# A change to a kernel

A Trainium2 kernel in raw Bass. Each change is traced through the code before it is run; then its result is given, and at the end why.

## The inputs

From the reference program:

~~~python
D_MODEL = 1024
BATCH = 1
SEQ = 1024
DEPTH = 1
DEC_BATCH = 8
DEC_SEQ = 1
PAST_LEN = 8192
PAGE_SIZE = 128
CONV_WIDTH = 3
CONV_A_WIDTH = D_MODEL // 2
SSM_WIDTH = D_MODEL // 2
SSM_GROUP = 16
SSM_GROUPS = SSM_WIDTH // SSM_GROUP
SSM_STATE = 64
D_FF = 2816
PLE_DIM = 256
NORM_EPS = 1e-6
DT_MIN = 1e-3
DT_MAX = 1e-1
IN_PROJ_WIDTH = 3 * CONV_A_WIDTH + SSM_WIDTH + 2 * D_MODEL
SPLITS = (CONV_A_WIDTH, 2 * CONV_A_WIDTH, 3 * CONV_A_WIDTH,
          3 * CONV_A_WIDTH + SSM_WIDTH, 3 * CONV_A_WIDTH + SSM_WIDTH + D_MODEL)
kernel_name = "hybrid_shortconv_s5_convffn_step"
~~~

The reference program's inputs, by name, type and shape:

~~~text
x_prompt: float32 [1, 1024, 1024]
x_sample: float32 [8, 1, 1024]
p_prompt: float32 [1, 1, 1024, 256]
p_sample: float32 [1, 8, 1, 256]
state_conv_a: float32 [1, 8, 2, 512]
state_ssm_re: float32 [1, 8, 32, 64]
state_ssm_im: float32 [1, 8, 32, 64]
state_ffn_conv: float32 [1, 8, 2, 2816]
norm_mix: float32 [1, 1024]
w_in: float32 [1, 1024, 4096]
conv_a_w: float32 [1, 3, 512]
conv_a_b: float32 [1, 512]
w_out_a: float32 [1, 512, 1024]
log_dt: float32 [1, 32]
lam_re: float32 [1, 32, 64]
lam_im: float32 [1, 32, 64]
b_re: float32 [1, 32, 64, 16]
b_im: float32 [1, 32, 64, 16]
c_re: float32 [1, 32, 16, 64]
c_im: float32 [1, 32, 16, 64]
d_skip: float32 [1, 512]
w_glu_a: float32 [1, 512, 1024]
w_glu_b: float32 [1, 512, 1024]
w_o: float32 [1, 1024, 1024]
norm_ffn: float32 [1, 1024]
w_up: float32 [1, 1024, 5632]
ffn_conv_w: float32 [1, 3, 2816]
ffn_conv_b: float32 [1, 2816]
w_down: float32 [1, 2816, 1024]
norm_ple: float32 [1, 1024]
w_ple_gate: float32 [1, 1024, 1024]
w_ple: float32 [1, 256, 1024]
norm_final: float32 [1024]
~~~

## The kernel

This version passes the check below. Parts that the changes do not touch are left out, as marked.

~~~python
import math
from contextlib import ExitStack
import concourse.bass as bass
from concourse import mybir
F32 = mybir.dt.float32
F32R = mybir.dt.float32r
I32 = mybir.dt.int32
ALU = mybir.AluOpType
ACT = mybir.ActivationFunctionType
P = 128
D = 1024
SEQ = 1024
# ... lines 13 to 16 left out
DT = D // P
CA = D // 2
CT = CA // P
FF = 2816
FT = FF // P
# ... lines 22 to 29 left out
HG = 16
NS = 64
CH = 8
NC = SEQ // CH
NBLK = NC // CH
# ... lines 35 to 53 left out
N_P5, G_P5 = 56, 48
NO = 2 * DT
N_P7, G_P7 = N_P5 + NO, G_P5 + NO
HT = T // 2
H0 = 256
ACC0 = 2 * DT - 1
KH = DT // 2
# ... lines 61 to 64 left out
KD = FT // 2
ND = 7 * KD
# ... lines 67 to 91 left out
def _stage_count(g, i=None, per_trip=0):
    if g % 2 == 0 or g < G_P4:
        n, each = 16 * (g // 2 + 1), 16
    elif g < G_P5:
        n, each = 16 * (G_P4 // 2) + 32 * ((g - G_P4) // 2 + 1), 32
    else:
        n, each = 16 * (G_P4 // 2) + 32 * DT + 16 * ((g - G_P5) // 2 + 1), 16
# ... lines 99 to 112 left out
def decoder_step(nc, a, out):
    ctx = ExitStack()
    with ctx:
# ... lines 116 to 136 left out
        OUTT = [at(f"OUTT{i}", [P, D], unit(16) + 4096 * i) for i in range(NOUT)]
# ... lines 138 to 141 left out
        XN = at("XN", [P, DT, D], B0)
# ... lines 143 to 153 left out
        PHW = at("PHW", [P, 2 * D], unit(4), F32R)
        PLW = at("PLW", [P, 2 * D], unit(6), F32R)
        PST = at("PST", [P, DT, PLE], unit(8))
        DST = at("DST", [P, 2, D], unit(10))
        PSTG = at("PSTG", [P, T], unit(15))
# ... lines 159 to 164 left out
        GA16 = at("GA16", [P, 32, HT], unit(16))
        GA = [[GA16[:, x, :] for x in (11, 13, 15, 12, 14, *range(16, 28, 2))],
              [GA16[:, x, :] for x in (*range(0, 12, 2), *range(1, 11, 2))],
              [GA16[:, x, :] for x in (28, 30, *range(17, 33, 2))] + [GA0[:, 0, :]],
# ... lines 169 to 202 left out
        WST = at("WST", [P, 2, D], W0)
        WH = at("WH", [P, 2 * D], W0 + 8192, F32R)
        WL = at("WL", [P, 2 * D], W0 + 16384, F32R)
# ... lines 206 to 212 left out
        TA = at("TA", [P, T], T0)
        TBf = at("TB", [P, T], T0 + TB4)
        TC = at("TC", [P, T], T0 + 2 * TB4)
        SQ = (TC, TA, TBf)
        XS = at("XS", [NB, D], T0)
# ... lines 218 to 237 left out
        uscr = nc.dram_tensor("uscr", [CA, T], F32, kind="Internal").ap()
# ... lines 239 to 242 left out
        tscr = nc.dram_tensor("tscr", [KD, P, 4, 512], F32, kind="Internal").ap()
# ... lines 244 to 313 left out
        s_gs = sem("s_gs")
        s_pwh = sem("s_pwh")
        s_pwl = sem("s_pwl")
# ... lines 317 to 324 left out
        s_xcd = sem("s_xcd")
# ... lines 326 to 328 left out
        s_wu = [sem(f"s_wu{r}") for r in range(4)]
# ... lines 330 to 332 left out
        s_up = sem("s_up")
        s_ua = sem("s_ua")
        s_ud = sem("s_ud")
        s_ga = [sem(f"s_ga{c}") for c in range(2)]
# ... lines 337 to 377 left out
        HCOLS = (slice(0, H0), slice(H0, HT))
# ... lines 379 to 392 left out
        def xc(i, lo, k):
            t = k + KH * lo
            if i in (X_A11, X_S3, X_A12, X_S2):
                return x_half(XCB[16 if i in (X_A11, X_S3) else 24], t, 0 if i in (X_A11, X_A12) else 1)
            return XCB[{X_S1: 0, X_A22: 4, X_S4: 32}[i]][:, t * HT:(t + 1) * HT]
        def x_raw(i, k):
            if i == X_S3:
                return S3T[:, (k + 2) % KH, :]
            m, h = {X_A11: (k, 0), X_S2: (k, 0), X_S1: (k, 1), X_A12: (k + KH, 0), X_A22: (k + KH, 1), X_S4: (k + KH, 0)}[i]
            return x_half(XT, m, h)
        def w_raw(s):
# ... lines 404 to 410 stand in the diff
        def dn_s1(k):
            return 4 * KH + 2 * k + 1
        def dn_s2(k):
            return 4 * KH + 2 * k + 2
        def dn_s3(k):
            return 4 * KH + 2 * KD + k + 1
        def dn_s4(k):
            return 4 * KH + 3 * KD + k + 1
        def first_raw(ab, kh):
            return WU0[:, ab, KH * kh:KH * (kh + 1), :].rearrange("p k n -> p (k n)")
        def up_raw(f, idx):
            if f == 0:
                return first_raw(*((0, 0), (1, 0), (0, 1), (1, 1), (0, 0), (0, 1), (1, 1))[idx])
            raw = {0: (0, 0), 2: (0, 1), 6: (1, 1)}.get(idx)
# ... lines 425 to 427 left out
        def step_done(eng, s):
            i, k = divmod(s, KD)
            if k == KD - 1:
                eng.wait_ge(s_dp, 4 * (i + 1))
            else:
                eng.wait_ge(s_dn, (KD - 1) * i + k + 1)
# ... lines 434 to 439 left out
        LAST_COLS = [slice(UCOL[c], UCOL[c + 1]) for c in range(NCH)]
# ... lines 441 to 444 left out
        def power_rows(eng, link, o, v, js, n, tmp, sign, between=()):
            nj = len(js)
            js = slice(js[0], js[-1] + 1)
# ... lines 448 to 452 left out
            add, sub = (ALU.add, ALU.subtract) if sign > 0 else (ALU.subtract, ALU.add)
# ... lines 454 to 464 left out
        def _(sp):
# ... lines 466 to 474 left out
            def load(slot, src, tiles=DT, off=0):
                dst = WST[:, slot, off * P:(off + tiles) * P].rearrange("p (k n) -> p k n", n=P)
                sp.dma_start(dst, src).then_inc(s_stage[slot], 16)
# ... lines 478 to 515 left out
            def load_u(q, U):
                src = uscr[q * P:(q + 1) * P, :].rearrange("(g h) t -> h g t", h=HG)
                for r in range(CH):
                    i = CH - 1 - r
                    sp.dma_start(U[r * HG:(r + 1) * HG, :, NB:NB + NC], src[:, :, i * NC:(i + 1) * NC]).then_inc(s_ul[q], 16)
                sp.dma_start(U[0:HG, :, 0:NB], src[:, :, SEQ:T]).then_inc(s_ul[q], 16)
                sp.dma_start(U[P - HG:P, :, NB + NC:UW], src[:, :, SEQ:T]).then_inc(s_ul[q], 16)
# ... lines 523 to 609 left out
            def wo_load(n):
                sp.wait_ge(s_wl, G_P5 + n - 1)
# ... lines 612 to 615 left out
            def up_load(f):
                if f >= 2:
                    sp.wait_ge(s_wlu, 7 * (f - 1))
                for ab in range(2):
                    sp.dma_start(WU[:, f % 2, ab] if f else WU0[:, ab], tiles_of(wup, f + ab * FT)).then_inc(s_wu[f % 2], 16)
            def p_store(m):
                sp.wait_ge(s_pe, m + 1)
                src = PSTG if m % 2 == 0 else (TA if m == 1 else TC)
                sp.dma_start(pscr[m], src[:, :]).then_inc(s_pp[2 if m == 1 else m % 2], 16)
            def g_store(f):
                sp.wait_ge(s_g, f + 1)
                sp.dma_start(gscr[f], TC[:, :]).then_inc(s_gs, 16)
            def t_load(k):
                b = k % 2
                if k < 2:
                    sp.wait_ge(s_xcd, 7 * KH)
                else:
                    sp.wait_ge(s_tst, 16 * (k - 1))
                for kh in range(2):
                    sp.dma_start(TP[b][:, 2 * kh:2 * kh + 2, :].rearrange("p a n -> p (a n)"), wdn[:, k + kh * KD, :]).then_inc(s_td[b], 16)
            def t_store(k):
                sp.wait_ge(s_tp, 4 * (k + 1))
                sp.dma_start(tscr[k], TP[k % 2][:, :, :]).then_inc(s_tst, 16)
            wo_load(0)
            sp.wait_ge(s_po, N_P5 - 2)
# ... lines 641 to 645 left out
            sp.dma_start(DST[:, :, :], wpl).then_inc(s_p, 16)
            for n in range(1, NO):
                if n + 1 < NO:
                    wo_load(n + 1)
                if n >= 2:
                    sp.wait_ge(s_ev, N_P5 + n - 1)
                    x2_store(n - 2)
                    xr_load(n)
                if n == 3:
                    sp.wait_ge(s_tl, DT + 1)
                    up_load(0)
            sp.wait_ge(s_ev, N_P5 + NO - 1)
            x2_store(NO - 2)
            sp.wait_ge(s_ev, N_P5 + NO)
            x2_store(NO - 1)
            sp.wait_ge(s_po, N_P5 + NO)
            up_load(1)
# ... lines 663 to 676 stand in the diff
                    sp.wait_ge(s_wlu, 7 * (FT - 1 + q // 2))
                else:
                    sp.wait_ge(s_wlu, NU + 2 * (q - 4) + 2)
                for s in range(2 * q, min(2 * q + 2, ND)):
                    i, k = divmod(s, KD)
                    if i == D_P6 and k < 2:
# ... lines 683 to 689 stand in the diff
                if count:
                    sp.wait_ge(s_xr[0], 16 * (DT + count))
                m, h = KH if b in (A12, A22) else 0, 1 if b in (A21, A22) else 0
                dst = XT[:, m * T:(m + KH) * T].rearrange("p (m t) -> p m t", t=T)[:, :, h * HT:(h + 1) * HT]
                sp.dma_start(dst, x2scr[m:m + KH, :, h * HT:(h + 1) * HT].rearrange("m p t -> p m t")).then_inc(s_xr[0], 16)
# ... lines 695 to 709 stand in the diff
            w_load(5)
            w_load(6)
            sp.wait_ge(s_up, 7 * FT)
            x_load(A11, 0)
            g_store(FT - 1)
            sp.wait_ge(s_gs, 16 * FT)
            g_load(GA16[:, 9:10, :], FT - 1, 1, 0, s_ga[1])
            for q in range(7, (ND + 1) // 2):
                w_load(q)
                if q == 8:
                    sp.wait_ge(s_gb, 48)
                    g_load(GA0[:, 1:12, :], KD, KD, 1, s_gb)
                    g_load(GA16[:, 28:31:2, :], 0, 2, 1, s_gb)
                    g_load(GA16[:, 17:32:2, :], 2, 8, 1, s_gb)
                    g_load(GA0[:, 0:1, :], KD - 1, 1, 1, s_gb)
                if q in (11, 14, 17):
                    x_load({11: A12, 14: A22, 17: A21}[q], (q - 8) // 3)
            sp.wait_ge(s_wlu, NU + ND)
# ... lines 728 to 765 left out
        def _(pool):
# ... lines 767 to 773 left out
            def lo(g, slot, tiles=DT):
                pool.wait_ge(s_wh, g + 1)
                w = slice(slot * D, slot * D + tiles * P)
                nc.gpsimd.tensor_tensor(WL[:, w], WST[:, slot, 0:tiles * P], WH[:, w].bitcast(F32),
                                        ALU.subtract).then_inc(s_wl, 1)
            def add_squares(n):
                h, m = divmod(n, DT)
                u = slice(h * HT, (h + 1) * HT)
# ... lines 782 to 789 left out
            for g in range(4):
                lo(g, g % 2)
# ... lines 792 to 794 left out
            lo(4, 0)
            lo(5, 1)
            lo(6, 0)
            pool.wait_ge(s_mf, M_AP[1] + 1)
            clear_u(1)
            for g in range(7, 10):
                lo(g, g % 2)
            pool.wait_ge(s_md, M_IN(CT))
            nc.gpsimd.memset(TO[:, :, :], 0.0).then_inc(s_z, 1)
            for g in range(10, G_P3 + 1):
                lo(g, g % 2)
            with pool.Fori(0, DT) as m:
                lo(m * 2 + (G_P3 + 1), 1, CT)
                lo(m * 2 + (G_P3 + 2), 0)
            with pool.Fori(0, DT) as m:
                lo(m * 2 + (G_P4 + 1), 1)
# ... lines 811 to 819 stand in the diff
                tp = TP[k % 2]
                pool.wait_ge(s_td[k % 2], 32 * (k // 2 + 1))
                if j:
                    pool.wait_ge(s_tp, 4 * k + j)
# ... lines 824 to 830 stand in the diff
            lo(G_P7, 0)
            lo(G_P7 + 1, 1)
            lo(G_P7 + 2, 0)
            for m in range(1, DT - 2):
                lo(G_P7 + m + 2, m % 2)
        @block.scalar
        def _(act):
            own = _Steps(act, s_ac)
            copy = lambda o, i, f=ACT.Copy, **k: nc.scalar.activation(o, i, f, **k)
            def hi(g, slot, n_first, tiles=DT, i=None, per_trip=0):
                act.wait_ge(s_stage[slot], _stage_count(g, i, per_trip))
                if n_first is not None:
                    act.wait_ge(s_po, n_first)
                copy(WH[:, slot * D:slot * D + tiles * P], WST[:, slot, 0:tiles * P]).then_inc(s_wh, 1)
# ... lines 845 to 847 left out
            for k in range(len(XSTEPS) - 1):
                t0, t1 = XSTEPS[k:k + 2]
                src = a["x_prompt"][0, t0 * P:t1 * P, :].rearrange("(t p) d -> p t d", p=P)
                act.dma_start(XN[:, t0:t1, :], src).then_inc(s_x[k], 16)
# ... lines 852 to 877 left out
            hi(0, 0, None)
# ... lines 879 to 882 left out
            hi(1, 1, None)
# ... lines 884 to 893 left out
            copy(SSQ[:, 1, 0:DT + 1], SSQ[:, 0, 0:DT + 1], ACT.Sqrt, bias=EP[:, :], scale=1.0 / D).then_inc(s_xs, 1)
            hi(2, 0, N_U + 1)
            hi(3, 1, N_U + 2)
# ... lines 897 to 903 left out
            def conv_hi(q, part):
                g = 3 * q + part
                hi(G_P2 + g + 2, g % 2, N_P2 + g + 1)
# ... lines 907 to 921 left out
            hi(4, 0, N_U + 3)
            evict_misc(M_CB, CB[:, :, :], bank(M_CB)[:, 0:(CT + FT) * 16].rearrange("p (t n) -> p t n", n=16))
            store_u(2)
            hi(5, 1, N_P2)
# ... lines 926 to 985 left out
            hi(G_P3 + 1, 1, N_P3, CT)
            va_hi(3)
            def tiles_p3(i):
                for j in range(2):
# ... lines 990 to 994 left out
                    hi(g + 2, 0, i * 4 + (n + 1), DT, i, 4)
# ... lines 996 to 1001 left out
                    if j == 0 or not isinstance(i, int) or i == 0:
                        hi(g + 3, 1, i * 4 + (n + 2), CT, i, 4)
# ... lines 1004 to 1018 left out
            with act.Fori(0, 4) as i:
                for j in range(2):
                    n, g = N_P4 + 3 * j, G_P4 + 2 * j
                    hi(g + 1, 1, i * 6 + n, DT, i, 4)
                    hi(g + 2, 0, i * 6 + (n + 1), DT, i, 4)
# ... lines 1024 to 1028 left out
                    act.wait_ge(s_tf, i * 2 + (j + 2))
                    copy(tile(TH, i * 2 + j), TA[:, :]).then_inc(s_th, 1)
            def p_hi(k):
                act.wait_ge(s_md, M_PT + k + 1)
                if k < 4:
                    kk, h = divmod(k, 2)
                    copy(PH[:, kk * T + 512 * h:kk * T + 512 * (h + 1)], bank(M_PT + k)[:, :]).then_inc(s_ph, 1)
                else:
                    copy(PH[:, :].rearrange("p (k t) -> p k t", t=T)[:, :, SEQ:T],
                         bank(M_PT + k)[:, 0:2 * NB].rearrange("p (k t) -> p k t", t=NB)).then_inc(s_ph, 1)
            def x_hi(i, k):
                copy(xc(i, 0, k), x_raw(i, k)).then_inc(s_xch, 1)
# ... lines 1041 to 1047 stand in the diff
                    act.wait_ge(s_wu[f % 2], 32 * (f // 2 + 1))
                else:
                    act.wait_ge(s_ts, 4 * f + ({1: 1, 3: 3, 4: 2, 5: 4} if f else {4: 1, 1: 2, 3: 3, 5: 4})[idx])
                copy(WR[:, idx, 0, :], up_raw(f, idx)).then_inc(s_whu, 1)
            def token_sqrt(h):
                w = 10 * h
                o = SSQ[:, 0, 5 * h:5 * h + 4]
# ... lines 1055 to 1064 stand in the diff
                copy(TC[:, h * HT:(h + 1) * HT], x_half(XT, m, h), ACT.Square).then_inc(s_sq, 1)
# ... lines 1066 to 1072 stand in the diff
                        up_hi(0, idx)
                if n == DT:
                    token_sqrt(0)
                if n == DT + 1:
                    for idx in UP0[3:7]:
                        up_hi(0, idx)
                if n in (DT + 3, DT + 4):
                    for k in range(KH):
                        j = KH * (n - DT - 3) + k
                        act.wait_ge(s_nx, j + 1)
                        x_hi(X_HI[n - DT - 3], k)
            def p_evict(m):
                dst = PSTG if m % 2 == 0 else (TA if m == 1 else TC)
                act.wait_ge(s_pq, m + 1)
                if m == 0:
                    act.wait_ge(s_ev, N_P5 + NO)
# ... lines 1089 to 1095 left out
            def first_copy(f):
                act.wait_ge(s_up, 7 * f + 1)
# ... lines 1098 to 1102 left out
            def first_quarter(f):
                act.wait_ge(s_up, 7 * f + 3)
                if f:
                    act.wait_ge(s_fc, f)
                else:
                    act.wait_ge(s_xcd, 3 * KH)
                copy(TA[:, 0:HT], up_slot(0)).then_inc(s_ua, 1)
            def conv_tap(f):
                act.wait_ge(s_ud, 5 * f + 4)
                if f:
                    act.wait_ge(s_g, f)
                else:
                    act.wait_ge(s_xcd, 3 * KH)
                act.wait_ge(s_ua, 2 * f + 2)
                copy(TBf[:, :], TA[:, :], ACT.Identity, scale=KV[:, f + K_FW + 2 * FT:f + K_FW + 2 * FT + 1],
                     bias=KV[:, f + K_FB:f + K_FB + 1]).then_inc(s_fb, 1)
                copy(LAST[:, f + CT, :], TA[:, SEQ - 2:T])
            def gelu(f):
                act.wait_ge(s_fc, f + 1)
                copy(TBf[:, :], TBf[:, :], ACT.Gelu_apprx_tanh).then_inc(s_ge, 1)
            def dn_hi(s):
                if s < NW:
# ... lines 1125 to 1131 stand in the diff
                if s >= NA:
                    step_done(act, s - NA)
                elif s == NA - 1:
                    act.wait_ge(s_ud, 5 * FT)
                elif s:
                    act.wait_ge(s_up, 7 * (FT - 1) + 6)
                if i == D_P2:
                    act.wait_ge(s_ga[k // (KD - 1)], 32 if k < KD - 1 else 16)
                elif i == D_P1:
                    act.wait_ge(s_gb, 48)
                elif i == D_P4:
                    act.wait_ge(s_gb, 112)
# ... lines 1144 to 1154 left out
                p_evict(m)
            for k in range(KH):
                act.wait_ge(s_sx, 2 * KH + k + 1)
                x_hi(X_S2, k)
            p_evict(7)
            for k in range(KH):
                x_hi(X_S1, k)
            first_copy(0)
            for k in range(KH):
                x_hi(X_A22, k)
            up_hi(1, 0)
            act.wait_ge(s_xcd, 5 * KH)
# ... lines 1167 to 1174 stand in the diff
                if f:
                    first_copy(f)
                    gelu(f - 1)
                    nxt(0)
                    nxt(1)
                    first_quarter(f)
                    nxt(2)
                nxt(3)
                nxt(4)
                if f == FT - 1:
                    dn_ahi(0)
                nxt(5)
# ... lines 1187 to 1193 left out
            def y_hi(m, h0, h1):
                u = slice(m * T + h0 * HT, m * T + h1 * HT)
                copy(YH[:, u], XT[:, u], scale=KV[:, K_PLE + m:K_PLE + m + 1]).then_inc(s_xh, 1)
            def y_square(n, m, h0, h1):
                act.wait_ge(s_acc, ACC0 + n)
                u = slice(h0 * HT, h1 * HT)
# ... lines 1200 to 1202 left out
            for s in range(4, ND):
                dn_ahi(s)
                if s + 3 < ND:
                    dn_hi(s + 3)
                if s >= 6 * KD + 2 and early:
                    if len(early) == 8:
                        act.wait_ge(s_ud, 5 * FT + 24)
                        act.wait_ge(s_xcd, 7 * KH + 6 * KD)
# ... lines 1211 to 1215 left out
            hi(G_P7, 0, None)
            hi(G_P7 + 1, 1, None)
# ... lines 1218 to 1232 left out
            copy(SSQ[:, 0, 0:DT], PS[:, b, 0:DT], ACT.Sqrt, bias=EP[:, :], scale=1.0 / D)
            copy(SSQ[0:NB, 0, DT:DT + 1], PS[0:NB, b, DT:DT + 1], ACT.Sqrt, bias=EP[0:NB, :], scale=1.0 / D).then_inc(s_rt, 1)
            hi(G_P7 + 2, 0, N_P7 + 1)
# ... lines 1236 to 1253 left out
            def token_roots(g):
                act.wait_ge(s_sm, g + 1)
                for t in range(3 * g, 3 * g + 3):
                    if t in (3 * g, DT):
                        k = min(3, DT - t) if t < DT else 1
                        w = P if t < DT else NB
                        last = copy(RT[0:w, 0, t:t + k], PS[0:w, sums_bank(g), 400 + t:400 + t + k], ACT.Sqrt,
                                    bias=EP[0:w, :], scale=1.0 / D)
# ... lines 1262 to 1271 left out
            for m in range(1, DT - 1):
                if m + 2 < DT:
                    hi(G_P7 + m + 2, m % 2, N_P7 + m + 1)
                ple_gate(m, N_P7 + m)
                for k in {1: range(4, 12), 2: range(12, 15)}.get(m, ()):
# ... lines 1277 to 1298 left out
        def _(dve):
# ... lines 1300 to 1303 left out
            def exp_small(o, x, e1, e2, ei):
                link(ts_(x, x, -87.0, 88.0, ALU.max, ALU.min))
                link(ts_(e1, x, 1.0 / math.log(2.0), MAGIC, ALU.mult, ALU.add))
                link(ts_(e1, e1, MAGIC, None, ALU.subtract))
# ... lines 1308 to 1321 left out
            def split_x(c):
                for r in range(2):
                    dve.wait_ge(s_xe[r], 3 * (c + 1))
                for m in range(DT):
                    u = slice(UCOL[c], UCOL[c + 1])
                    dve.wait_ge(s_xh1, DT * c + m + 1)
                    stt(tile(XL, m)[:, u], tile(XT, m)[:, u], KV[:, K_MIX + m:K_MIX + m + 1], tile(XH, m)[:, u].bitcast(F32),
                        ALU.mult, ALU.subtract).then_inc(s_xl1, 1)
            def ct_evict(c):
                dve.wait_ge(s_md, M_CT + c + 1)
                both = bank(M_CT + c)[:, :].rearrange("p (j two h) -> p two j h", two=2, h=HG)
                for two in range(2):
                    rows = slice(two * NS, two * NS + NS)
# ... lines 1335 to 1366 left out
            link(ts_(KF[:, :, :], KF[:, :, :], MAGIC, MAGIC, ALU.add, ALU.subtract))
            for c in range(2):
# ... lines 1369 to 1371 left out
                src = E3[:, :]
                for part in (6.28125, 1.93500518798828125e-3, 3.0199159819e-7):
                    link(stt(dst, KF[:, c, :], -part, src, ALU.mult, ALU.add))
                    src = dst
# ... lines 1376 to 1417 left out
            link(tt(E2[:, :], Q1[:, 0, :], E2[:, :], ALU.subtract))
            link(tt(AP[:, COEF + 1, :], E2[:, :], E3[:, :], ALU.mult))
            def cmul(dst, src, by, n):
# ... lines 1421 to 1423 left out
                tt(q1, rows(src, 0), b[0], ALU.mult).then_inc(s_dv, 1)
                link2(tt(q2, rows(src, 1), b[1], ALU.mult))
                link(tt(rows(dst, 0), q1, q2, ALU.subtract))
                tt(q1, rows(src, 0), b[1], ALU.mult).then_inc(s_dv, 1)
                link2(tt(q2, rows(src, 1), b[0], ALU.mult))
# ... lines 1429 to 1457 left out
            link(tt(BB[:, 0], BB[:, 0], mt, ALU.subtract))
# ... lines 1459 to 1462 left out
            def cmac2(dst, src, row, w):
# ... lines 1464 to 1466 left out
                tt(t1, src, pw[0], ALU.mult)
                link(tt(t2, src, pw[1], ALU.mult))
                link(tt(dst, dst, t1, ALU.add))
                tt(dst[:, 0], dst[:, 0], t2[:, 1], ALU.subtract)
# ... lines 1471 to 1479 left out
            def scan_samples():
# ... lines 1481 to 1492 left out
                tt(dst[0], dst[0], t2, ALU.subtract)
# ... lines 1494 to 1498 left out
            def scan_spread(q):
                js = slice(4 * q, 4 * q + 4)
# ... lines 1501 to 1506 left out
                src = [blk[:, c, js, CH - 1, 0:NBLK - 1].unsqueeze(2).to_broadcast(shp) for c in range(2)]
                ends = S[:, js, :, SW - NBLK:SW]
                tt(t1, src[0], pw[0], ALU.mult)
                link(tt(t2, src[1], pw[1], ALU.mult))
                link(tt(dst[0], dst[0], t1, ALU.add))
                link(tt(dst[0], dst[0], t2, ALU.subtract))
                tt(t1, src[1], pw[0], ALU.mult)
                link(tt(t2, src[0], pw[1], ALU.mult))
# ... lines 1515 to 1544 left out
            def va_lo(q):
                dve.wait_ge(s_vh, q + 1)
                tt(tile(VA, VA_HI[q] + 1), TA[:, :], tile(VA, VA_HI[q]).bitcast(F32), ALU.subtract).then_inc(s_vl, 1)
# ... lines 1548 to 1554 left out
            for two in range(2):
                rows = slice(two * NS, two * NS + NS)
# ... lines 1557 to 1580 left out
            with dve.Fori(0, 4) as i:
# ... lines 1582 to 1596 left out
                tt(tile(YGL, i), TC[:, :], tile(YGH, i).bitcast(F32), ALU.subtract).then_inc(s_yl2, 1)
# ... lines 1598 to 1601 left out
            with dve.Fori(0, 4) as i:
                own.enter(i, 2)
                for j in range(2):
# ... lines 1605 to 1616 left out
                    tt(tile(TL, m), TA[:, :], tile(TH, m).bitcast(F32), ALU.subtract).then_inc(s_tl, 1)
                own.leave(4)
            def p_lo(k):
                dve.wait_ge(s_ph, k + 1)
                if k < 4:
                    kk, h = divmod(k, 2)
                    w = slice(kk * T + 512 * h, kk * T + 512 * (h + 1))
                    tt(PL[:, w], bank(M_PT + k)[:, :], PH[:, w].bitcast(F32), ALU.subtract).then_inc(s_mf, 1)
                else:
                    w3 = lambda t: t.rearrange("p (k t) -> p k t", t=T)[:, :, SEQ:T]
                    tt(w3(PL[:, :]), bank(M_PT + k)[:, 0:2 * NB].rearrange("p (k t) -> p k t", t=NB),
                       w3(PH[:, :].bitcast(F32)), ALU.subtract).then_inc(s_mf, 1)
            def roots_half(h):
                c = 5 * h
                dve.wait_ge(s_rt, h + 1)
                nc.vector.reciprocal(SSQ[0:4, 1, c + 4:c + 5], SSQ[0:4, 0, c + 4:c + 5])
                nc.vector.reciprocal(SSQ[:, 1, c:c + 4], SSQ[:, 0, c:c + 4]).then_inc(s_r7, 1)
# ... lines 1634 to 1643 left out
            def x_lo(i, k):
                dve.wait_ge(s_xch, KH * X_HI.index(i) + k + 1)
                tt(xc(i, 1, k), x_raw(i, k), xc(i, 0, k).bitcast(F32), ALU.subtract).then_inc(s_xcd, 1)
            def first_lo(j):
                idx = UP0[j]
                dve.wait_ge(s_whu, j + 1)
                tt(WR[:, idx, 1, :], up_raw(0, idx), WR[:, idx, 0, :].bitcast(F32), ALU.subtract).then_inc(s_wlu, 1)
            def first_sum(t):
                b11, b12, b21, b22 = first_raw(0, 0), first_raw(1, 0), first_raw(0, 1), first_raw(1, 1)
                if t == 0:
                    dve.wait_ge(s_wlu, 3)
                else:
                    dve.wait_ge(s_ts, t)
                o, x, y = ((b11, b12, b11), (b12, b22, b12), (b22, b22, b11), (b21, b21, b22))[t]
                tt(o, x, y, ALU.subtract).then_inc(s_ts, 1)
            for n in range(NO):
                h, m = divmod(n, DT)
# ... lines 1661 to 1679 stand in the diff
                    roots_spread(0)
                if n in (DT + 2, DT + 3):
                    for k in range(KH):
                        x_norm(KH * (n - DT - 2) + k, 0)
                if n in (DT + 4, DT + 5):
                    for k in range(KH):
                        x_lo((X_A11, X_A12)[n - DT - 4], k)
            def token_roots_inverted():
                dve.wait_ge(s_rt, 3)
                nc.vector.reciprocal(SSQ[0:NB, 1, DT:DT + 1], SSQ[0:NB, 0, DT:DT + 1])
                nc.vector.reciprocal(SSQ[:, 1, 0:DT], SSQ[:, 0, 0:DT]).then_inc(s_r7, 1)
# ... lines 1691 to 1695 left out
            def x_s3(k):
# ... lines 1697 to 1701 left out
                tt(x_raw(X_S3, k), x_raw(X_A11, k), x_half(XT, k, 1), ALU.subtract).then_inc(s_sx, 1)
# ... lines 1703 to 1706 left out
            def x_s2(k):
                dve.wait_ge(s_sx, KH + k + 1)
                dve.wait_ge(s_xcd, k + 1)
                tt(x_raw(X_S2, k), x_raw(X_S1, k), x_raw(X_A11, k), ALU.subtract).then_inc(s_sx, 1)
            def x_s4(k):
                dve.wait_ge(s_xcd, KH + k + 1)
                dve.wait_ge(s_sx, 2 * KH + k + 1)
                tt(x_raw(X_S4, k), x_raw(X_A12, k), x_raw(X_S2, k), ALU.subtract).then_inc(s_sx, 1)
            def second(f):
                dve.wait_ge(s_up, 7 * f + 4)
# ... lines 1717 to 1721 left out
            def b_late(f):
                dve.wait_ge(s_up, 7 * f + 5)
                if f:
                    dve.wait_ge(s_gs, 16 * f)
                else:
                    dve.wait_ge(s_pp[1], 48)
                dve.wait_ge(s_ud, 5 * f + 2)
                tt(TC[:, HT:T], up_slot(3), UU3, ALU.add).then_inc(s_ud, 1)
            def a_late(f):
                dve.wait_ge(s_up, 7 * f + 6)
                if f:
                    dve.wait_ge(s_ge, f)
                else:
                    dve.wait_ge(s_xcd, 3 * KH)
                tt(TA[:, HT:T], up_slot(2), UU2, ALU.add).then_inc(s_ud, 1)
            def b_early(f):
                dve.wait_ge(s_up, 7 * f + 7)
# ... lines 1739 to 1746 left out
            def up_lo(f, idx):
                dve.wait_ge(s_whu, 7 * f + idx + 1)
                tt(WR[:, idx, 1, :], up_raw(f, idx), WR[:, idx, 0, :].bitcast(F32), ALU.subtract).then_inc(s_wlu, 1)
            def w_sum(f, t):
                dve.wait_ge(s_wu[f % 2], 32 * (f // 2 + 1))
                blk = lambda ab, kh: WU[:, f % 2, ab, KH * kh:KH * (kh + 1), :].rearrange("p k n -> p (k n)")
                b11, b12, b21, b22 = blk(0, 0), blk(1, 0), blk(0, 1), blk(1, 1)
                if f:
                    dve.wait_ge(s_wlu, 7 * (f - 1) + (1, 4, 3, 5)[t] + 1)
                if t >= 2:
                    dve.wait_ge(s_ts, 4 * f + t)
                o, x, y = ((2, b22, b12), (0, b12, b11), (1, b22, TS[:, 0, :]), (3, b21, TS[:, 1, :]))[t]
                tt(TS[:, o, :], x, y, ALU.subtract).then_inc(s_ts, 1)
            def dn_wlo(s):
                if s < ND:
                    dve.wait_ge(s_whu, NU + s + 1)
                    tt(WR[:, s % NW, 1, :], w_raw(s), WR[:, s % NW, 0, :].bitcast(F32), ALU.subtract).then_inc(s_wlu, 1)
            def dn_alo(s):
                dve.wait_ge(s_xch, 7 * KH + s + 1)
                tt(AR[s % NA][:, 1, :], dn_raw(s), AR[s % NA][:, 0, :].bitcast(F32), ALU.subtract).then_inc(s_xcd, 1)
# ... lines 1767 to 1770 left out
            def sum_s2(k):
                dve.wait_ge(s_sx, dn_s1(k))
                dve.wait_ge(s_xcd, 7 * KH + D_P1 * KD + k + 1)
                tt(GA[A11][k], GA[A21][k], GA[A11][k], ALU.subtract).then_inc(s_sx, 1)
            def sum_s3(k):
                dve.wait_ge(s_sx, dn_s2(k))
                if k >= 4:
                    dve.wait_ge(s_xcd, 7 * KH + D_P7 * KD + k - 3)
                tt(AT[:, k % 4, :], GA[A22][k], GA[A11][k], ALU.subtract).then_inc(s_sx, 1)
            def sum_s4(k):
                dve.wait_ge(s_sx, dn_s2(k))
                dve.wait_ge(s_xcd, 7 * KH + D_P2 * KD + k + 1)
                tt(GA[A12][k], GA[A12][k], GA[A11][k], ALU.subtract).then_inc(s_sx, 1)
            def dn_evict(i, p):
                dve.wait_ge(s_dp, 4 * i + p + 1)
                if p == 0:
                    dve.wait_ge(s_xr[0], 16 * (DT + {D_P2: 1, D_P1: 1, D_P6: 2, D_P7: 3}.get(i, 4)))
# ... lines 1788 to 1791 left out
            roots_half(1)
# ... lines 1793 to 1798 left out
                x_lo(X_S3, k)
            for k in range(KH):
                x_s1(k)
            for k in range(KH):
                x_s2(k)
            for k in range(KH):
                x_lo(X_S2, k)
            for k in range(KH):
                x_s4(k)
            for i in (X_S1, X_A22, X_S4):
                for k in range(KH):
# ... lines 1810 to 1833 stand in the diff
                    dn_alo(3)
                nxt(6)
                gated(f)
            def y_lo(n, m, h0, h1):
                dve.wait_ge(s_xh, n + 1)
                u = slice(m * T + h0 * HT, m * T + h1 * HT)
                stt(YL[:, u], XT[:, u], KV[:, K_PLE + m:K_PLE + m + 1], YH[:, u].bitcast(F32), ALU.mult, ALU.subtract).then_inc(s_xl, 1)
            def y_add(n, h0, h1):
                dve.wait_ge(s_sq, NO + n + 1)
                if n == 0:
                    nc.vector.tensor_copy(SSC[:, 3:4], EP[:, :]).then_inc(s_acc, 1)
                    return
                dve.wait_ge(s_acc, ACC0 + n)
                u = slice(h0 * HT, h1 * HT)
# ... lines 1848 to 1850 left out
            for s in range(4, ND):
                i, k = divmod(s, KD)
                if 0 <= s - D_P1 * KD - 5 < KD:
                    sum_s1(s - D_P1 * KD - 5)
                    sum_s2(s - D_P1 * KD - 5)
                if 0 <= s + 2 - D_P7 * KD < KD:
                    sum_s3(s + 2 - D_P7 * KD)
                if i == D_P5:
                    sum_s4(k)
                dn_alo(s)
# ... lines 1861 to 1864 left out
                if s >= 6 * KD + 3 and early:
                    if len(early) == 8:
                        dve.wait_ge(s_xcd, 7 * KH + 6 * KD)
# ... lines 1868 to 1934 left out
        def _(pe):
            mm, tr = nc.tensor.matmul, nc.tensor.transpose
            def product(n, wait_n, slot_off, ks, xh, xl, ready=None, wh=WH, wl=WL):
# ... lines 1938 to 1940 left out
                for k in range(ks):
                    if ready is not None:
                        ready(k)
                    w = slice(slot_off + k * P, slot_off + (k + 1) * P)
                    for r, (ww, xx) in enumerate(((wh, xh), (wh, xl), (wl, xh))):
                        for c in range(NCH):
                            cols = slice(k * T + c * TN, k * T + (c + 1) * TN)
# ... lines 1948 to 1956 left out
            def sum_squares(h):
                pe.wait_ge(s_acc, DT + (DT - 1) * h)
                pe.wait_ge(s_sq, DT * (h + 1))
                for t in range(5):
                    cols = slice(h * HT + t * P, h * HT + min(t * P + P, HT))
# ... lines 1962 to 1972 left out
            def token_squares():
                pe.wait_ge(s_acc, ACC0 + 12)
                for t in range(DT + 1):
                    cols = slice(t * P, min(t * P + P, T))
# ... lines 1977 to 1985 left out
            def x_turn(t):
# ... lines 1987 to 1989 left out
                for half in range(2):
                    if t >= 2:
                        pe.wait_ge(s_xe[half], t - 1)
                    for m in range(4):
                        f = slice((4 * half + m) * P, (4 * half + m + 1) * P)
                        src = XN[:, t, f] if t < DT else XS[:, f]
                        last = tr(xbank(t, half)[:, m * P:m * P + w], src, IDN[0:w, 0:w])
                    last.then_inc(s_xt, 1)
            def u_chunk(n, c, first):
# ... lines 1999 to 2001 left out
                for k in range(DT):
                    if first:
                        pe.wait_ge(s_xl1, DT * c + k + 1)
                    ws = slice(n * D + k * P, n * D + (k + 1) * P)
# ... lines 2006 to 2010 left out
            def u_product(q, between=None):
# ... lines 2012 to 2014 left out
                for k in range(DT):
                    if between is not None:
                        between(k)
                    ws = slice((q % 2) * D + k * P, (q % 2) * D + (k + 1) * P)
# ... lines 2019 to 2091 left out
            product(N_P2 + 1, N_P2 + 1, D, DT, XH, XL)
# ... lines 2093 to 2136 left out
            def conv_product(q, part):
                g, n = G_P2 + 3 * q + part, N_P2 + 3 * q + part
                group(g)
                product(n, n, (g % 2) * D, DT, XH, XL)
# ... lines 2141 to 2150 left out
            def out_a(n, wait_n, g):
                group(g)
                pe.wait_ge(s_ev, wait_n - 1)
                for k in range(CT):
                    pe.wait_ge(s_vl, k + 1)
                    w = slice(D + k * P, D + (k + 1) * P)
                    for r, (ww, lo) in enumerate(((WH, 0), (WH, 1), (WL, 0))):
                        x = tile(VA, VA_HI[k] + lo)
# ... lines 2159 to 2179 left out
            def glu(n, wait_n, g):
                group(g)
                product(n + 1, wait_n + 1, D, CT, YGH, YGL, lambda k: pe.wait_ge(s_yl2, k + 2))
                product(n + 2, wait_n + 2, D + CT * P, CT, YGH, YGL)
# ... lines 2184 to 2202 left out
            def wo_product(n):
                h, m = divmod(n, DT)
                group(G_P5 + n)
                pe.wait_ge(s_ev, N_P5 + (-1, 0, 0)[n] if n < 3 else N_P5 + n - 2)
                last = None
                for k in range(DT):
                    if n == 0:
                        pe.wait_ge(s_tl, k + 2)
                    w = slice((n % 2) * D + k * P, (n % 2) * D + (k + 1) * P)
                    for r, (ww, xx) in enumerate(((WH, TH), (WH, TL), (WL, TH))):
                        for c in range(2):
                            last = mm(pair_cols(wo_bank(n), c), ww[:, w], x_half(xx, k, h)[:, HCOLS[c]],
                                      start=(k == 0 and r == 0), stop=(k == DT - 1 and r == 2))
                last.then_inc(s_po, 1)
            for n in range(NO):
# ... lines 2218 to 2224 stand in the diff
                    sum_squares(0)
                if n == DT + 1:
                    root_spread(0)
# ... lines 2228 to 2234 stand in the diff
                    pe.wait_ge(s_pe, m - 1)
                last = None
                for k in range(PT):
                    if m == 1 and k == 1:
                        root_spread(1)
                    w = slice(k * D + m * P, k * D + (m + 1) * P)
                    for r, (ww, xx) in enumerate(((PHW, PH), (PHW, PL), (PLW, PH))):
                        for c in range(NCH):
                            last = mm(PS[:, 3 * half_set + c, 0:TN], ww[:, w], xx[:, k * T + c * TN:k * T + (c + 1) * TN],
                                      start=(k == 0 and r == 0), stop=(k == PT - 1 and r == 2))
                last.then_inc(s_pq, 1)
# ... lines 2246 to 2249 left out
            def up_product(f, idx):
# ... lines 2251 to 2273 left out
                for k in range(KH):
                    if f == 0:
                        pe.wait_ge(s_xcd, KH * X_LO.index(idx) + k + 1)
                    w = slice(k * P, (k + 1) * P)
                    for r, (lo, xl) in enumerate(((0, 0), (0, 1), (1, 0))):
                        for c in range(2):
                            last = mm(pair_cols(b, c), WR[:, idx, lo, w], xc(idx, xl, k)[:, HCOLS[c]],
                                      start=(first and k == 0 and r == 0), stop=(k == KH - 1 and r == 2),
                                      skip_group_check=not first)
                last.then_inc(s_up, 1)
# ... lines 2284 to 2286 left out
            def dn_block(i, ks):
                for p in range(4):
                    for k in ks:
                        s = i * KD + k
                        if p == 0:
                            pe.wait_ge(s_wlu, NU + s + 1)
                            pe.wait_ge(s_xcd, 7 * KH + s + 1)
# ... lines 2294 to 2300 left out
                        for r, (lo, xl) in enumerate(((0, 0), (0, 1), (1, 0))):
                            for c in range(2):
                                last = mm(pair_cols(DN_BANK[p], c), WR[:, s % NW, lo, p * P:(p + 1) * P], AR[s % NA][:, xl, HCOLS[c]],
                                          start=(i in DN_FRESH and k == 0 and r == 0), stop=(k == KD - 1 and r == 2),
                                          skip_group_check=i not in DN_FRESH)
                        if k == KD - 1:
# ... lines 2307 to 2309 left out
            for i in range(7):
                dn_block(i, (0, 1))
                for k in range(2, KD - 2):
                    dn_block(i, (k,))
                dn_block(i, (KD - 2, KD - 1))
            def first_gate():
                group(G_P7)
                pe.wait_ge(s_ud, 5 * FT + 28)
                for lo in range(2):
                    for k in range(DT):
                        pe.wait_ge(s_xl if lo else s_xh, k + 1 if k < KH else k + 3)
                        if lo and k == DT - 1:
                            token_squares()
                        w = slice(k * P, (k + 1) * P)
                        for ww, xx in (((WH, YL),) if lo else ((WH, YH), (WL, YH))):
                            for c in range(NCH):
                                last = mm(PS[:, 3 * gate_set(0) + c, 0:TN], ww[:, w], xx[:, k * T + c * TN:k * T + (c + 1) * TN],
                                          start=(k == 0 and lo == 0 and ww is WH), stop=(k == DT - 1 and lo == 1))
                last.then_inc(s_po, 1)
            first_gate()
            def gate_product(m, ready):
# ... lines 2331 to 2335 left out
                for k in range(DT):
                    ready(k)
                    w = slice((m % 2) * D + k * P, (m % 2) * D + (k + 1) * P)
# ... lines 2339 to 2365 left out
            def last_gate(c):
# ... lines 2367 to 2369 left out
                for k in range(DT):
                    ws = slice(D + k * P, D + (k + 1) * P)
# ... lines 2372 to 2375 left out
            def square_sums(g):
# ... lines 2377 to 2379 left out
                for t in range(3 * g, 3 * g + 3):
                    cols = slice(t * P, min(t * P + P, T))
# ... lines 2382 to 2418 left out
_OUTS = [("y_prompt", (1, SEQ, D)), ("y_sample", (NB, 1, D)),
# ... lines 2420 to 2438 left out
~~~

## The check

Each version is built for the chip and then run in the instruction-level simulator with its race detector on. The run must end, and the outputs must be finite and agree with the reference within bounds. A version can fail by a data race, a semaphore race, a deadlock, NaN or inf, wrong values, a read of memory that it has not written, or a refusal by the build. The simulator fills memory that was never written with NaN and refuses most reads of bytes that still belong to an earlier tile.

## Change 1, to the kernel above

~~~diff
--- before.py
+++ after.py
@@ -404,7 +404,7 @@
             return RW[:, s // 2 % 4, s % 2, :]
         def w_raw_count(s):
             q = s // 2
-            return (32 * (FT // 2) if q % 4 < 2 else 0) + 32 * (q // 4) + (16 if s == ND - 1 else 32)
+            return (32 * (FT // 2) if q % 4 >= 2 else 0) + 32 * (q // 4) + (16 if s == ND - 1 else 32)
         def dn_raw(s):
             i, k = divmod(s, KD)
             return AT[:, k % 4, :] if i == D_P7 else GA[DN_A[i]][k]
@@ -663,14 +663,14 @@
             for m in range(DT):
                 p_store(m)
             sp.wait_ge(s_wl, G_P7)
-            for f in range(FT):
+            for f in range(FT - 1):
                 if f:
                     g_store(f - 1)
                 if f + 2 < FT:
                     up_load(f + 2)
-                if f >= 3 and f % 2:
-                    t_store((f - 3) // 2)
-                if f % 2 == 0:
+                if f % 2:
+                    t_store(f // 2)
+                else:
                     t_load(f // 2)
             def w_load(q):
                 if q < 4:
@@ -683,7 +683,7 @@
                         sp.wait_ge(s_tst, 16 * KD)
                     src = {D_P2: wdn[:, k + KD, 0:512], D_P1: wdn[:, k, 0:512], D_P6: tscr[k, :, T_2, :], D_P7: tscr[k, :, T_3, :],
                            D_P4: tscr[k, :, T_4, :], D_P5: tscr[k, :, T_1, :], D_P3: wdn[:, k + KD, 512:D]}[i]
-                    sp.dma_start(w_raw(s), src).then_inc(s_wu[q % 4], 16)
+                    sp.dma_start(w_raw(s), src).then_inc(s_wu[(q + 2) % 4], 16)
             def g_load(dst, t0, n, h, landed):
                 sp.dma_start(dst, gscr[t0:t0 + n, :, h * HT:(h + 1) * HT].rearrange("k p t -> p k t")).then_inc(landed, 16)
             def x_load(b, count):
@@ -695,15 +695,17 @@
             w_load(0)
             w_load(1)
             t_store(KD - 1)
+            sp.wait_ge(s_gs, 16 * (FT - 5))
+            sp.wait_ge(s_up, 7 * (FT - 1) + 1)
+            g_load(GA16[:, 0:12:2, :], KD, 6, 0, s_ga[0])
             w_load(2)
             w_load(3)
-            sp.wait_ge(s_gs, 16 * (FT - 1))
-            sp.wait_ge(s_up, 7 * (FT - 1) + 1)
-            g_load(GA16[:, 0:12:2, :], KD, 6, 0, s_ga[0])
+            g_store(FT - 2)
             sp.wait_ge(s_up, 7 * (FT - 1) + 2)
-            g_load(GA16[:, 1:9:2, :], KD + 6, 4, 0, s_ga[0])
             g_load(GA16[:, 11:16:2, :], 0, 3, 0, s_gb)
             g_load(GA16[:, 12:15:2, :], 3, 2, 0, s_gb)
+            sp.wait_ge(s_gs, 16 * (FT - 1))
+            g_load(GA16[:, 1:9:2, :], KD + 6, 4, 0, s_ga[0])
             w_load(4)
             sp.wait_ge(s_up, 7 * (FT - 1) + 3)
             g_load(GA16[:, 16:27:2, :], 5, 6, 0, s_gb)
@@ -811,9 +813,10 @@
                 lo(m * 2 + (G_P4 + 2), 0)
             pool.wait_ge(s_ev, N_P4 + 3 * (DT - 1) + 1)
             nc.gpsimd.memset(RS[:, :], 0.0).then_inc(s_acc, 1)
+            lo(G_P5 + 1, 1)
             for n in range(NO):
-                if n + 1 < NO:
-                    lo(G_P5 + n + 1, (n + 1) % 2)
+                if n + 2 < NO:
+                    lo(G_P5 + n + 2, n % 2)
                 if n % DT < DT - 1:
                     add_squares(n)
             def t_sum(k, j):
@@ -824,7 +827,7 @@
                 o, x, y = ((T_1, 1, 0), (T_3, 3, 1), (T_2, 3, T_1), (T_4, 2, T_2))[j]
                 nc.gpsimd.tensor_tensor(tp[:, o, :], tp[:, x, :], tp[:, y, :], ALU.subtract).then_inc(s_tp, 1)
             pool.wait_ge(s_po, N_P5 + NO)
-            pool.wait_ge(s_xcd, 7 * KH)
+            pool.wait_ge(s_up, 7)
             for f in range(1, FT):
                 for j in (range(4) if f == FT - 1 else ((0, 1) if f % 2 else (2, 3))):
                     t_sum((f - 1) // 2, j)
@@ -1041,7 +1044,7 @@
             def up_hi(f, idx):
                 if f == 0:
                     act.wait_ge(s_md, M_PT + 5)
-                    act.wait_ge(s_pwl, 1)
+                    act.wait_ge(s_pwl, 2)
                 else:
                     act.wait_ge(s_up, 7 * (f - 1) + idx + 1)
                 if idx in (0, 2, 6):
@@ -1055,10 +1058,11 @@
                 act.wait_ge(s_nm, h + 1)
                 copy(o, PS[:, 6, w:w + 4], ACT.Sqrt, bias=EP[:, :], scale=1.0 / D)
                 copy(SSQ[0:4, 0, 5 * h + 4:5 * h + 5], PS[0:4, 6, w + 4:w + 5], ACT.Sqrt, bias=EP[0:4, :], scale=1.0 / D).then_inc(s_rt, 1)
+            hi(G_P5 + 1, 1, N_P5)
             for n in range(NO):
                 h, m = divmod(n, DT)
-                if n + 1 < NO:
-                    hi(G_P5 + n + 1, (n + 1) % 2, N_P5 + n)
+                if n + 2 < NO:
+                    hi(G_P5 + n + 2, n % 2, N_P5 + n + 1)
                 act.wait_ge(s_ev, N_P5 + n + 1)
                 if m:
                     act.wait_ge(s_acc, (DT - 1) * h + m + 1)
@@ -1066,7 +1070,7 @@
                 if n == 2:
                     act.wait_ge(s_p, 48)
                     copy(PHW[:, :], DST[:, :, :].rearrange("p f n -> p (f n)")).then_inc(s_pwh, 1)
-                for k in {3: (0, 1), 4: (2, 3), 5: (4,)}.get(n, ()):
+                for k in {3: (0, 1), 5: (2, 3), 7: (4,)}.get(n, ()):
                     p_hi(k)
                 if n == DT - 1:
                     for idx in UP0[0:3]:
@@ -1125,7 +1129,7 @@
                     act.wait_ge(s_up, 7 * (FT - 1) + s + 1)
                 else:
                     step_done(act, s - NW)
-                act.wait_ge(s_wu[s // 2 % 4], w_raw_count(s))
+                act.wait_ge(s_wu[(s // 2 + 2) % 4], w_raw_count(s))
                 copy(WR[:, s % NW, 0, :], w_raw(s)).then_inc(s_whu, 1)
             def dn_ahi(s):
                 i, k = divmod(s, KD)
@@ -1167,8 +1171,8 @@
             act.wait_ge(s_sx, 4 * KH)
             for k in range(KH):
                 x_hi(X_S4, k)
+            first_quarter(0)
             up_hi(1, 1)
-            first_quarter(0)
             up_hi(1, 2)
             for f in range(FT):
                 nxt = (lambda idx: up_hi(f + 1, idx)) if f + 1 < FT else dn_hi
@@ -1661,19 +1665,21 @@
                 dve.wait_ge(s_xr[n % 2], 16 * (n // 2 + 1))
                 dve.wait_ge(s_po, N_P5 + n + 1)
                 tt(x_half(XT, m, h), pair(wo_bank(n)), xr(n), ALU.add).then_inc(s_ev, 1)
-                for k in {3: (0, 1), 4: (2, 3), 5: (4,)}.get(n, ()):
+                for k in {3: (0, 1), 5: (2, 3), 7: (4,)}.get(n, ()):
                     p_lo(k)
-                if n == 5:
+                if n in (4, 6):
                     dve.wait_ge(s_pwh, 1)
-                    tt(PLW[:, :], DST[:, :, :].rearrange("p f n -> p (f n)"), PHW[:, :].bitcast(F32), ALU.subtract).then_inc(s_pwl, 1)
+                    f = n // 2 - 2
+                    w = slice(f * D, (f + 1) * D)
+                    tt(PLW[:, w], DST[:, f, :], PHW[:, w].bitcast(F32), ALU.subtract).then_inc(s_pwl, 1)
                 if n == DT - 1:
                     for j in range(3):
                         first_lo(j)
                 if n == DT:
                     for t in range(4):
                         first_sum(t)
+                    roots_half(0)
                 if n == DT + 1:
-                    roots_half(0)
                     for j in range(3, 7):
                         first_lo(j)
                 if n == DT + 2:
@@ -1810,24 +1816,29 @@
                     x_lo(i, k)
             for f in range(FT):
                 nxt = (lambda idx: up_lo(f + 1, idx)) if f + 1 < FT else dn_wlo
-                if f + 1 < FT:
+                if 0 < f < FT - 1:
                     for t in range(4):
                         w_sum(f + 1, t)
                 second(f)
                 third(f)
+                if f == 0:
+                    for t in range(4):
+                        w_sum(1, t)
+                    b_late(0)
                 nxt(0)
                 nxt(1)
                 nxt(2)
-                b_late(f)
+                if f:
+                    b_late(f)
                 nxt(3)
+                a_late(f)
                 if f == FT - 1:
                     dn_alo(0)
-                a_late(f)
-                if f == FT - 1:
                     dn_alo(1)
-                    dn_alo(2)
                 nxt(4)
                 b_early(f)
+                if f == FT - 1:
+                    dn_alo(2)
                 nxt(5)
                 conv_a(f)
                 if f == FT - 1:
@@ -2218,7 +2229,7 @@
                 wo_product(n)
                 if n == 2:
                     pe.wait_ge(s_p, 48)
-                for k in {2: (0, 1), 3: (2, 3), 4: (4,)}.get(n, ()):
+                for k in {2: (0, 1), 4: (2, 3), 6: (4,)}.get(n, ()):
                     transpose_p(k)
                 if n == DT:
                     pe.wait_ge(s_mf, M_PT + 5)
@@ -2228,7 +2239,7 @@
             def p_product(m, half_set):
                 if m == 0:
                     pe.wait_ge(s_ev, N_P5 + NO - 1)
-                    pe.wait_ge(s_pwl, 1)
+                    pe.wait_ge(s_pwl, 2)
                 elif m == 1:
                     pe.wait_ge(s_ev, N_P5 + NO)
                 else:
~~~

### Trace

1. The diff, hunk by hunk.
- `w_raw_count` plus the `s_wu[(q + 2) % 4]` edits: the `RW` loads of the down phase move to other semaphores.
- SP loop: `range(FT - 1)`, with `t_store(f // 2)` at odd f and `t_load(f // 2)` at even f. It touches `TP[0..1]`, `tscr`, `s_tst`, `s_tp`, `s_td`.
- SP tail: new order of `g_load`, `g_store(FT - 2)`, `w_load(2)`, `w_load(3)`, with waits on `s_gs` and `s_up`.
- Pool and ACT `hi`/`lo` of phase 5: one tile earlier (`WH`, `WL`, `WST`).
- Pool `t_sum` start: `s_xcd` becomes `s_up >= 7`.
- `PLW` split in two halves, `s_pwl` reaching 2; waits in ACT and PE become 2.
- `p_hi`/`p_lo`/`transpose_p` steps spread out (`M_PT` banks, `s_md`, `s_mf`).
- ACT: `first_quarter(0)` ahead of `up_hi(1, 1)`.
- DVE: `roots_half(0)` earlier; `w_sum(1, t)`, `b_late`, `a_late`, `dn_alo` reordered.

2. `s_wu`. FT = 22 and KD = 11, so ND = 77. `up_load(f)` adds 32 to `s_wu[f % 2]`, 11 times each, so 352 on semaphores 0 and 1. New mapping: q = 0, 1 go to semaphores 2, 3; q = 2, 3 to 0, 1. The count for q = 2 is 352 + 0 + 32 = 384; for q = 0 it is 32; for q = 38 (s = 76 alone, semaphore 0) it is 352 + 288 + 16 = 656. These match the increments. Could `w_load(2)` help meet the wait of 352 for f = 20? `w_load(2)` waits `s_wlu >= 7 * 22`, after every `up_lo` of f = 20 and f = 21, so no. `w_load(0)` and `w_load(1)`, now issued earlier, use semaphores that `up_load` does not touch. Closed.

3. The `TP` schedule, by hand.
- f = 0: `t_load(0)` into `TP[0]`.
- f = 1: `t_store(0)`, waits `s_tp >= 4`.
- f = 2: `t_load(1)` into `TP[1]`.
- f = 3: `t_store(1)`, waits `s_tp >= 8`.
- f = 4: `t_load(2)` into `TP[0]`, waits `s_tst >= 16`.
- f = 19: `t_store(9)`. f = 20: `t_load(10)`. The tail does `t_store(10)`.
All 11 blocks are loaded and stored, and the final `s_tst >= 16 * KD` covers every store.

4. How many stores are outstanding when `t_load(k)` waits `16 * (k - 1)`? Before the change, `t_store(k)` stood at f = 2k + 3, so at f = 2k exactly stores 0..k-2 had been issued, and the threshold was the whole sum. After it, `t_store(k - 1)` stands at f = 2k - 1, so k stores are issued while the wait asks for k - 1. At k = 2, stores 0 and 1 have both been issued and the wait is 16.

5. Does anything order store 0's completion before store 1's issue? `t_store(1)` waits `s_tp >= 8`, which comes from `t_sum(1, 3)`. That chain waits on `s_td[1]` and `s_tp`, and `s_td[1]` comes from `t_load(1)`, whose wait is `s_xcd >= 7 * KH` since k < 2. The `t_sum` body is fully printed and has no `s_tst`. On SP, between f = 1 and f = 3, stand `g_store(1)`, `g_store(2)` (on `s_g`), `up_load(4)`, `up_load(5)` (on `s_wlu`). The stages behind `s_g` wait on `s_gs`, `s_up`, `s_ge` and the like in printed lines; `s_tst` has printed waits only in `t_load` and `w_load`. So both stores can be in flight on `s_tst`.

6. Could the common SP queue supply the order? The Trainium skill, on DMA, says HWDGE completion is not FIFO per issuing engine. It also says two DMAs in flight on one semaphore may fill an intermediate count with a mixture, since each engine posts its own +1. So `s_tst >= 16` may be met by, for example, 10 increments from store 0 and 6 from store 1. `t_load(2)` would then overwrite `TP[0]` while store 0 still reads it. The pattern recurs at every k from 2 to 10; at k = 10 the wait is 144 with stores 0..9 issued. This is a wait that different increments can meet.

7. The other partial wait: `sp.wait_ge(s_gs, 16 * (FT - 5))` is 272, with 20 g_stores issued. `g_store(19)` followed `s_g >= 20`, from `gated(19)`, after `b_late(19)` which waited `s_gs >= 304`. So 272 is already certain, and tiles 11..16 have landed. The later `16 * 21` is the full sum, since `g_store(20)` is the last issued. This closes, and the contrast with step 5 stands: `s_tst` has no such consumer.

8. SP tail, deadlock? `b_late(21)` needs `s_gs >= 336`, that is `g_store(20)`. That follows `w_load(3)`, which needs `s_wlu >= 154`, reached by `up_lo(21, 6)` in DVE trip 20, before `gated(20)`. Trip 21 then needs `dn_hi(0..2)`, served by `w_load(0)` and `w_load(1)`, already issued. No cycle shows.

9. Phase 5 pipelining. ACT at n = 1 does `hi(G_P5 + 3, 1, N_P5 + 2)`: product 1, the last reader of `WH` slot 1, is done. SP issues `wo_load(3)` at n = 2 after `s_wl >= G_P5 + 2`, given by the Pool's hoisted `lo(G_P5 + 1, 1)`, before its `s_ev` wait. At n = 3, `hi(G_P5 + 5, 1, N_P5 + 4)` needs `wo_load(5)`, behind `lo(G_P5 + 3)` of Pool trip 1 and behind `s_ev` N_P5 + 2. No cycle.

10. `PLW` and `p_*`. DVE writes half 0 at n = 4 and half 1 at n = 6, in bounds at 0:1024 and 1024:2048. ACT's `up_hi(0)` starts at n = 7 and PE's `p_product` comes later; both wait 2. PE transposes at 2, 4, 6 precede ACT and DVE at 3, 5, 7, and PE's `s_mf` wait at n = 8 follows `p_lo(4)` of DVE n = 7. Closed.

11. ACT and DVE at f = 0: `w_sum(1, t)` now follows `second(0)` and `third(0)`, and `up_hi(1, 1)` needs `s_ts >= 5`. With `first_quarter(0)` ahead of it, `s_ua` no longer sits behind `s_ts`. `roots_half(0)` at n = 8 needs `token_sqrt(0)` from ACT n = 8, fed by PE `sum_squares(0)`; no printed wait of those needs DVE's later work. Pool's `s_up >= 7` start is guarded by `s_td`, whose load waits on `s_xcd`. Bodies of `second` and `third` are partly left out, so this rests on the printed lines.

12. Weighing. The fault met first is at f = 4: `t_load(2)` waits `s_tst >= 16` with two unordered stores raising that semaphore. It depends on no runtime value, and the `TP[0]` overwrite is its consequence. No other printed place fails. The forecast is a semaphore race on `s_tst`; the remaining doubt is whether the detector takes same-queue DMA completions as ordered.

Verdict before the run: it fails with a semaphore race (chance of passing: 13 in 100).

### Result

The version passed the check.

## Why change 1 passed

A near version failed with a semaphore race:

~~~text
SemaphoreRace: SP (I-831) increments semaphore 212:s_wu1 from 352 to 368 and is not ordered after Activation (I-2741)'s wait for it >= 352, which can be met by SP (I-818) (incremented it to 336), SP (I-819) (incremented it to 352) and also by SP (I-819) (incremented it to 352) and this update: on hardware the wait may pass after either.
~~~

From that version to this one:

~~~diff
--- before.py
+++ after.py
@@ -405,5 +405,5 @@
         def w_raw_count(s):
             q = s // 2
-            return (32 * (FT // 2) if q % 4 < 2 else 0) + 32 * (q // 4) + (16 if s == ND - 1 else 32)
+            return (32 * (FT // 2) if q % 4 >= 2 else 0) + 32 * (q // 4) + (16 if s == ND - 1 else 32)
         def dn_raw(s):
             i, k = divmod(s, KD)
@@ -684,5 +684,5 @@
                     src = {D_P2: wdn[:, k + KD, 0:512], D_P1: wdn[:, k, 0:512], D_P6: tscr[k, :, T_2, :], D_P7: tscr[k, :, T_3, :],
                            D_P4: tscr[k, :, T_4, :], D_P5: tscr[k, :, T_1, :], D_P3: wdn[:, k + KD, 512:D]}[i]
-                    sp.dma_start(w_raw(s), src).then_inc(s_wu[q % 4], 16)
+                    sp.dma_start(w_raw(s), src).then_inc(s_wu[(q + 2) % 4], 16)
             def g_load(dst, t0, n, h, landed):
                 sp.dma_start(dst, gscr[t0:t0 + n, :, h * HT:(h + 1) * HT].rearrange("k p t -> p k t")).then_inc(landed, 16)
@@ -1130,5 +1130,5 @@
                 else:
                     step_done(act, s - NW)
-                act.wait_ge(s_wu[s // 2 % 4], w_raw_count(s))
+                act.wait_ge(s_wu[(s // 2 + 2) % 4], w_raw_count(s))
                 copy(WR[:, s % NW, 0, :], w_raw(s)).then_inc(s_whu, 1)
             def dn_ahi(s):
~~~

The place where the near version broke was the set of down-phase loads that share `s_wu` with `up_load`. SP now leaves its loop at `range(FT - 1)`, and `g_store(FT - 2)` comes after `w_load(3)`. So `w_load(0)` and `w_load(1)` are held only by waits such as `s_g >= 20` and `s_wlu >= 147`, which cover neither the last block's waits nor the completion of its loads.

Semaphores 0 and 1 end the up phase at 11 × 32 = 352. In the near version `w_load(1)` still raised `s_wu[1]`. This is the message's step from 352 to 368, unordered with Activation's wait for 352.

Here `s_wu[(q + 2) % 4]` sends q = 0 and 1 to semaphores 2 and 3. Semaphores 0 and 1 are first reused by q = 2 and 3, which wait for `s_wlu >= 154`. That count includes every `up_lo(21, idx)`, each behind the matching `up_hi` and its `s_wu` dependencies. `w_raw_count` and the wait in `dn_hi` move with the loads: q = 2 expects 352 + 32 = 384.

The rule comes from the message: an increment that could help meet a wait without being counted by it must be ordered after that wait, or after the increments that the wait counted. Before the change, `g_store(20)` stood ahead of `w_load(0)` and waited for `s_g >= 21`, which protected the old mapping.

On a chip. No chip run of this version is shown, and a pass in the simulator leaves that open.

The trace in hindsight. Step 4 counted the issued stores rightly. Steps 5 and 6 went wrong, and the contrast in step 7 and the verdict in step 12 rested on them. Step 5 followed `s_tp` and `s_td` but looked there only for a wait on `s_tst`, and assumed that no other completion orders the two stores. `t_load(k)` is issued on SP between `t_store(k - 1)` and `t_store(k)`. `t_sum` waits for its full `s_td` count, and `t_store(k)` waits for the `s_tp` that follows.

The Trainium skill says a semaphore increment lands after every earlier write from that SDMA engine, across queues. If these 128-partition transfers all use 16 engines, store 0 has landed before store 1 is issued, so step 6's mixture of 10 and 6 cannot arise. Step 6 used the not-FIFO warning, whose example is a later transfer on fewer engines.

This is the likely reason. No message speaks of `s_tst`, and the near message's set of I-819 and I-831 without I-818 shows no whole-transfer FIFO in the checker. Step 2 did close the near version's real risk, using 154.

To carry over. When loads move earlier and share a semaphore with an older stream, check that each new increment is ordered after the older stream's last waits, or after the increments that those waits counted. Before calling a partial count ambiguous, look for another full DMA completion, awaited between the two increments, that already orders them.
